# A change to a kernel

A Trainium2 kernel in Tile for eight cores. Each change is traced through the code before it is run; then its result is given, and at the end why.

## The inputs

From the reference program:

~~~python
D_MODEL = 1024
BATCH = 1
SEQ = 512
DEPTH = 1
CHUNK = 64
POOL_WINDOWS = (2, 4, 8, 16)
POOL_GROUPS = len(POOL_WINDOWS)
D_POOL = D_MODEL // 2
POOL_GC = D_POOL // POOL_GROUPS
RWKV_HEAD = 64
D_RWKV = D_MODEL
RWKV_HEADS = D_RWKV // RWKV_HEAD
D_DECAY_LORA = 64
D_AAA_LORA = 64
D_GATE_LORA = 160
D_FF = 4 * D_MODEL
N_BRANCH = 2
D_SHIFTED = 3 * D_RWKV + D_DECAY_LORA + D_AAA_LORA + D_GATE_LORA
D_IN = D_POOL + D_SHIFTED + N_BRANCH * D_MODEL
SHIFT_SPLITS = (D_RWKV, 2 * D_RWKV, 3 * D_RWKV, 3 * D_RWKV + D_DECAY_LORA,
                3 * D_RWKV + D_DECAY_LORA + D_AAA_LORA)
ALPHA = (2 * DEPTH) ** 0.25
BETA = (8 * DEPTH) ** -0.25
LN_EPS = 1e-5
GN_EPS = 64e-5
kernel_name = "hybrid_pool_rwkv7_adaln_deepnorm"
_drawn_inputs = setup_float32
def setup_float32(seed: int = 0) -> dict:
    key = jax.random.key(0)
    ks = jax.random.split(key, 28)
    L = DEPTH
    def nrm(k, shape, scale):
        return jax.random.normal(k, shape, jnp.float32) * scale
    return {
        "x": nrm(ks[0], (BATCH, SEQ, D_MODEL), 1.0),
        "c": nrm(ks[1], (BATCH, D_MODEL), 1.0),
        "w_ada": nrm(ks[2], (L, D_MODEL, 6 * D_MODEL), 0.5 * D_MODEL ** -0.5),
        "b_ada": nrm(ks[3], (L, 6 * D_MODEL), 0.02),
        "w_in": nrm(ks[4], (L, D_MODEL, D_IN), D_MODEL ** -0.5),
        "mu_shift": jax.random.uniform(ks[5], (L, D_SHIFTED), jnp.float32),
        "pool_mix": nrm(ks[6], (L, POOL_GROUPS, POOL_GC, POOL_GC), POOL_GC ** -0.5),
        "pool_scale": 1.0 + nrm(ks[7], (L, D_POOL), 0.1),
        "w_pool_up": nrm(ks[8], (L, D_POOL, D_MODEL), D_POOL ** -0.5),
        "w0": jax.random.uniform(ks[9], (L, D_RWKV), jnp.float32, -4.0, 1.0),
        "w_decay_up": nrm(ks[10], (L, D_DECAY_LORA, D_RWKV), 0.5 * D_DECAY_LORA ** -0.5),
        "a0": nrm(ks[11], (L, D_RWKV), 0.5),
        "w_aaa_up": nrm(ks[12], (L, D_AAA_LORA, D_RWKV), 0.5 * D_AAA_LORA ** -0.5),
        "w_gate_up": nrm(ks[13], (L, D_GATE_LORA, D_RWKV), D_GATE_LORA ** -0.5),
        "k_k": 0.85 + nrm(ks[14], (L, D_RWKV), 0.05),
        "k_a": 1.0 + nrm(ks[15], (L, D_RWKV), 0.05),
        "r_k": nrm(ks[16], (L, RWKV_HEADS, RWKV_HEAD), 0.1),
        "gn_g": 1.0 + nrm(ks[17], (L, D_RWKV), 0.05),
        "gn_b": nrm(ks[18], (L, D_RWKV), 0.02),
        "w_rwkv_up": nrm(ks[19], (L, D_RWKV, D_MODEL), D_RWKV ** -0.5),
        "w_out": nrm(ks[20], (L, D_MODEL, D_MODEL), BETA * D_MODEL ** -0.5),
        "ln1_g": 1.0 + nrm(ks[21], (L, D_MODEL), 0.05),
        "ln1_b": nrm(ks[22], (L, D_MODEL), 0.02),
        "w_ff1": nrm(ks[23], (L, D_MODEL, D_FF), D_MODEL ** -0.5),
        "w_ff2": nrm(ks[24], (L, D_FF, D_MODEL), BETA * D_FF ** -0.5),
        "ln2_g": 1.0 + nrm(ks[25], (L, D_MODEL), 0.05),
        "ln2_b": nrm(ks[26], (L, D_MODEL), 0.02),
    }
def setup_float32(seed=0):
    import zlib
    import numpy as np
    out = dict(_drawn_inputs(seed))
    spreads = {}
    factors = {'w_decay_up': 5.059,
     'k_k': 8.0,
     'k_a': 5.424,
     'gn_g': 7.825,
     'gn_b': 28.394,
     'ln1_b': 2.713,
     'ln2_b': 2.806,
     'pool_scale': 3.348}
    for name, (base, spread) in spreads.items():
        noise = np.random.default_rng([zlib.crc32(name.encode()), seed]).standard_normal(out[name].shape)
        drawn = base * np.exp(spread * noise) if base else spread * noise
        out[name] = __import__('jax').numpy.asarray(drawn.astype(out[name].dtype))
    for name, factor in factors.items():
        out[name] = (out[name] * factor).astype(out[name].dtype)
    return out
def setup_inputs():
    return {k: jnp.asarray(v).astype(jnp.bfloat16) for k, v in setup_float32(0).items()}
~~~

## The kernel

This version passes the check below. Parts that the changes do not touch are left out, as marked.

~~~python
import math
import numpy as np
import concourse.bass as bass
import concourse.tile as tile
from concourse import mybir
AF = mybir.ActivationFunctionType
ALU = mybir.AluOpType
BF = mybir.dt.bfloat16
F32 = mybir.dt.float32
AX = ("core_a", "core_b", "hbm")
GROUPS = [list(range(8))]
ALPHA = 2.0 ** 0.25
LN_EPS = 1e-5
GN_EPS = 64e-5
E05 = math.exp(-0.5)
NBIAS = 8
def input_shard_spec():
    return {
# ... lines 19 to 23 left out
        "w_ff1": (None, None, AX), "w_ff2": (None, AX, None),
    }
def _consts():
    i = np.arange(128)
    same_head = (i[:, None] // 64) == (i[None, :] // 64)
    ident = np.eye(128)
    ones_h = same_head.astype(np.float64)
    cen = ident - same_head / 64.0
# ... lines 32 to 38 left out
    d_ = low & blk(16)
    dT = up & blk(16)
    e1T = up & blk(32) & ~blk(16)
    e2T = up & ~blk(32)
    id2 = (p == f)
# ... lines 44 to 49 stand in the diff
    bf16 = ml_dtypes.bfloat16
    ident_np, cb_np = _consts()
    t_ident = nc.inline_tensor(ident_np.astype(bf16), name="c_ident")
    t_cb = nc.inline_tensor(cb_np.astype(bf16), name="c_cb")
    sm = np.ones((128, 8, 64), np.float32)
    sm[:, :, 0] = 0.0
    inv = np.zeros((8, 4, 64), np.float32)
    for r in range(8):
        for g, w in enumerate((2, 4, 8, 16)):
# ... lines 59 to 65 stand in the diff
        stack = ExitStack()
        cur = [stack.enter_context(tc.sbuf_pool(name="phase_a", bufs=1))]
        def sb(shape, dt=BF, tag=None, bufs=1):
            cnt[0] += 1
            if tag:
                return cur[0].tile(shape, dt, name=f"t{cnt[0]}", tag=tag, bufs=bufs)
            return cur[0].tile(shape, dt, name=f"t{cnt[0]}")
        def kp(shape, dt=BF):
            cnt[0] += 1
            return keep.tile(shape, dt, name=f"k{cnt[0]}")
        def ps(shape, dt=F32):
            cnt[0] += 1
            return pp.tile(shape, dt, name=f"p{cnt[0]}", tag="ps", bufs=8)
        def const(val):
            t = kp([128, 1], F32)
# ... lines 81 to 87 stand in the diff
                    tc.add_manual_dep(d.ins, g.ins.name, mybir.DependencyInfo(mybir.DependencyClass.Sync, mybir.DependencyReason.DATA), reason="load order")
# ... lines 89 to 95 stand in the diff
        prow = sb([128, 128])
        prow2 = sb([128, 128])
        P_.memset(prow[:], 0.0)
        P_.memset(prow2[:], 0.0)
        v1 = lambda n, k: ins[n][0].rearrange("(a c) -> a c", a=k)
        x_own = sb([64, 1024])
# ... lines 102 to 151 stand in the diff
                ld(out=prow2[row:row + 1, :], in_=v1(nm, 1))
            ld(out=prow2[7:8, :], in_=ins["r_k"].rearrange("o h n -> o (h n)"))
# ... lines 154 to 169 stand in the diff
            for h in range(2):
                ld(out=wpu[:, h * 2:h * 2 + 2], in_=ins["w_pool_up"][0][h * 256:(h + 1) * 256].rearrange("(k p) c -> p k c", p=128))
            for w, nm in ((wru, "w_rwkv_up"), (wout, "w_out")):
                for h in range(4):
                    ld(out=w[:, h * 2:h * 2 + 2], in_=ins[nm][0][h * 256:(h + 1) * 256].rearrange("(k p) c -> p k c", p=128))
            for h in range(2):
                ld(out=wf1[:, h * 4:h * 4 + 4], in_=ins["w_ff1"][0][h * 512:(h + 1) * 512].rearrange("(k p) c -> p k c", p=128))
            for h in range(2):
                ld(out=wf2[:, h * 2:h * 2 + 2], in_=ins["w_ff2"][0][h * 256:(h + 1) * 256].rearrange("(k p) c -> p k c", p=128))
        ones_h, cen, j64, onesm = (cb[:, i * 128:(i + 1) * 128] for i in range(4))
        mD, mDT, mE1T, mE2T, mUP, mUPI, mID = (cb[:, 512 + i * 64:512 + (i + 1) * 64] for i in range(7))
        bc8 = lambda m: m.unsqueeze(1).to_broadcast([128, 8, 64])
        c05 = const(0.5)
        c_lneps = const(LN_EPS)
        c_gneps = const(GN_EPS)
        c_nb = const(1e-28 * 2.0 ** 30)
        c_15 = const(15.0 * math.log(2.0))
        def gather(dst, src, pattern, rearr=False):
            with tc.collective(replica_groups=GROUPS, shared_outs=[dst], sems=1) as cc:
                (r,) = cc.sems
                if rearr:
                    inc = cc.remote_dma_broadcast_einops(dst, src, remote_sem=r, rearrange=pattern)
                else:
# ... lines 193 to 198 stand in the diff
        V.tensor_tensor(out=cond[:], in0=ch[:], in1=cT[:], op=ALU.mult)
        def modpart(w, n):
            p = ps([128, 512])
            for j in range(n):
                T_.matmul(p[:, j:j + 1], lhsT=w[:, j * 128:(j + 1) * 128], rhs=cond[:], start=True, stop=True)
            part = sb([128, n], F32)
            g = V.tensor_copy(part[:], p[:, 0:n])
            if n == 16:
# ... lines 207 to 262 stand in the diff
                T_.matmul(pl[:, m, :], lhsT=wlo[:, k, m * 128:(m + 1) * 128], rhs=hown[:, k, :], start=k == 0, stop=k == 7)
        lo = sb([128, 3, 64])
        lt = sb([128, 3, 64], F32)
        lx = sb([128, 3, 64])
        for m in range(3):
            S_.activation(lt[:, m, :], pl[:, m, 15:79], AF.Copy, scale=col(10 + m))
            V.scalar_tensor_tensor(out=lx[:, m, :], in0=pl[:, m, 16:80], scalar=omu[:, 10 + m:11 + m], in1=lt[:, m, :], op0=ALU.mult, op1=ALU.add)
        S_.activation(lo[0:64, 0, :], lx[0:64, 0, :], AF.Tanh)
        V.tensor_copy(lo[64:128, 0, :], lx[64:128, 0, :])
        g_lo = S_.activation(lo[:, 1:3, :], lx[:, 1:3, :], AF.Sigmoid)
        loads2(g_lo)
        loa = sb([128, 8, 192])
        gather(loa[:], lo[:].rearrange("p a b -> p (a b)"), "R p f -> S p R f")
        loa4 = loa[:].rearrange("p r (m t) -> p r m t", m=3)
        HF = (0, 1)
        smask = sb([128, 4, 64], F32)
        P_.memset(smask[:], 1.0)
        P_.memset(smask[:, :, 0:1], 0.0)
# ... lines 281 to 354 stand in the diff
            S_.copy(gsd[:, :, s, :], p[:].rearrange("p (a b) -> p a b", b=64))
        gal = kp([128, 8, 128])
        gather(gal[:], gsd[:].rearrange("p a s t -> p a (s t)"), "R p S f -> S p R f", rearr=True)
        ppo = ps([128, 4, 80])
        for g in range(4):
            for k in range(8):
# ... lines 361 to 366 stand in the diff
            for c in range(4):
                for h in range(2):
                    for i, (l, r) in enumerate(terms):
                        T_.matmul(p[HS[h], c, :], lhsT=l(h, c), rhs=r(h, c), start=i == 0, stop=i == len(terms) - 1)
            return p
        hold = {}
        def hps(dt=F32):
            if dt not in hold:
                hold[dt] = ps([128, 8, 64], dt)
                return hold[dt][:, 0:4, :]
            return hold.pop(dt)[:, 4:8, :]
        tm = lambda t: (lambda h, c: t[HS[h], c, :])
        idm = lambda h, c: ident[HS[h], HS[h]]
        def masked(p, m):
            o = half()
            V.tensor_tensor(out=o[:], in0=p[:], in1=bc4(m), op=ALU.mult)
            return o
        def pmasked(p, m):
            t = evac(p, S_)
            o = half()
            P_.tensor_tensor(out=o[:], in0=t[:], in1=bc4(m), op=ALU.mult)
            return o
        def evac(p, eng, rot=True):
            o = sb([128, 4, 64], tag="ev", bufs=20) if rot else half()
            if eng is S_:
                S_.copy(o[:], p[:])
            else:
                V.tensor_copy(o[:], p[:])
            return o
        VS, SV = (V, S_), (S_, V)
        def trans(hf, src):
            p = hps(BF)
            for c in range(4):
                for h in range(2):
                    T_.transpose(p[HS[h], c, :], src[HS[h], c, :], ident[HS[h], HS[h]])
# ... lines 402 to 454 stand in the diff
        for c in range(8):
            f, q = c // 4, c % 4
            if c < 7:
                for h in range(2):
                    o = pch[HS[h], c, :]
                    T_.matmul(o, lhsT=btt[f][HS[h], q, :], rhs=U0[f][HS[h], q, :], start=True, stop=False)
                    T_.matmul(o, lhsT=ktt[f][HS[h], q, :], rhs=vt[f][HS[h], q, :], start=False, stop=c == 0)
                    if c:
                        T_.matmul(o, lhsT=Gm[f][HS[h], q, :], rhs=Sst[HS[h], c, :], start=False, stop=True)
                V.tensor_copy(Sst[:, c + 1, :], pch[:, c, :])
            for h in range(2):
                o = po[f][HS[h], q, :]
                T_.matmul(o, lhsT=U0[f][HS[h], q, :], rhs=rbT[f][HS[h], q, :], start=True, stop=False)
# ... lines 468 to 473 stand in the diff
        V.tensor_copy(pc2[:], ptr2[:, 0:64])
        col2 = lambda i: pc2[:, i:i + 1]
        rkm = sb([128, 128])
        P_.tensor_scalar(out=rkm[:], in0=ones_h, scalar1=col2(7), scalar2=None, op0=ALU.mult)
        pg = ps([128, 512])
        T_.matmul(pg[:], lhsT=wg[:, 0, :], rhs=loa4[:, :, 1, :], start=True, stop=False)
        T_.matmul(pg[:], lhsT=wg[0:32, 1, :], rhs=loa4[0:32, :, 2, :], start=False, stop=True)
        gs = sb([128, 512])
        S_.copy(gs[:], pg[:])
        gg = sb([128, 512])
        P_.tensor_scalar(out=gg[:], in0=gs[:], scalar1=col2(8), scalar2=None, op0=ALU.mult)
        pb = ps([128, 512])
        bb = []
        for hf in HF:
            rk = half()
            P_.tensor_tensor(out=rk[:], in0=r0[hf][:], in1=k2[hf][:], op=ALU.mult)
            T_.matmul(pb[:, hsl(hf)], lhsT=rkm[:], rhs=fl(rk), start=True, stop=True)
            bv = half()
            V.tensor_tensor(out=fl(bv), in0=pb[:, hsl(hf)], in1=fl(v0[hf]), op=ALU.mult)
            b2 = half()
            P_.tensor_scalar(out=fl(b2), in0=fl(bv), scalar1=col2(9), scalar2=None, op0=ALU.add)
            b3 = half()
            P_.tensor_tensor(out=fl(b3), in0=fl(b2), in1=gs[:, hsl(hf)], op=ALU.mult)
            bb.append(b3)
        of = kp([128, 8, 64])
        oa = kp([128, 8, 64])
        for hf in HF:
            osb = half()
            S_.copy(osb[:], po[hf][:])
            pco = hps()
            T_.matmul(flp(pco), lhsT=cen, rhs=fl(osb), start=True, stop=True)
            osq = half()
            S_.square(osq[:], pco[:])
            pvar = hps()
            T_.matmul(flp(pvar), lhsT=j64, rhs=fl(osq), start=True, stop=True)
            lnv = sb([128, 257], F32, tag="sh", bufs=3)[:, 0:256]
            S_.activation(lnv, flp(pvar), AF.Ln, bias=c_gneps[:])
            rst = half()
            g_rst = S_.activation(fl(rst), lnv, AF.Exp, scale=-0.5)
            y1, y2 = half(), half()
            V.tensor_tensor(out=fl(y1), in0=fl(rst), in1=gg[:, hsl(hf)], op=ALU.mult)
# ... lines 515 to 521 stand in the diff
        V.tensor_scalar(out=g1p[:], in0=mb2[:], scalar1=1.0, scalar2=None, op0=ALU.add)
        gt1 = g1p[:, 0:8]
        sh2 = mb2[:, 8:16]
        sc2 = g1p[:, 16:24]
        gt2 = g1p[:, 24:32]
        A2 = kp([128, 8], F32)
        V.tensor_tensor(out=A2[:], in0=pc2[:, 17:25], in1=sc2, op=ALU.mult)
        B2 = kp([128, 8], F32)
        V.tensor_tensor(out=B2[:], in0=pc2[:, 25:33], in1=sc2, op=ALU.mult)
        B2b = kp([128, 8], F32)
        V.tensor_tensor(out=B2b[:], in0=B2[:], in1=sh2, op=ALU.add)
        s2 = sb([128, 4, 80], F32)
        P_.tensor_tensor(out=s2[:, :, 1:80], in0=u[:, :, 1:80], in1=u[:, :, 0:79], op=ALU.add)
        s4 = sb([128, 4, 80], F32)
        P_.tensor_tensor(out=s4[:, 1:4, 3:80], in0=s2[:, 1:4, 3:80], in1=s2[:, 1:4, 1:78], op=ALU.add)
        s8 = sb([128, 4, 80], F32)
        P_.tensor_tensor(out=s8[:, 2:4, 7:80], in0=s4[:, 2:4, 7:80], in1=s4[:, 2:4, 3:76], op=ALU.add)
        s16 = sb([128, 4, 80], F32)
        P_.tensor_tensor(out=s16[:, 3, 15:80], in0=s8[:, 3, 15:80], in1=s8[:, 3, 7:72], op=ALU.add)
        ms = sb([128, 4, 64], F32)
        for g, t in enumerate((s2, s4, s8, s16)):
            P_.tensor_tensor(out=ms[:, g, :], in0=t[:, g, 16:80], in1=invc[:, g, :], op=ALU.mult)
        mm = sb([128, 4, 64])
        P_.tensor_tensor(out=mm[:], in0=ms[:], in1=u[:, :, 16:80], op=ALU.subtract)
        pmx = hps()
        for g in range(4):
            T_.matmul(pmx[:, g, :], lhsT=pmix[:, g, :], rhs=mm[:, g, :], start=True, stop=True)
        mp = sb([128, 4, 64])
        for g in range(4):
            S_.activation(mp[:, g, :], pmx[:, g, :], AF.Copy, scale=col2(13 + g))
        pyp = ps([128, 8, 64])
        for b in range(8):
            for g in range(4):
                T_.matmul(pyp[:, b, :], lhsT=wpu[:, g, b * 128:(b + 1) * 128], rhs=mp[:, g, :], start=g == 0, stop=g == 3)
        sg = kp([128, 8, 2, 64])
        with tc.issue_after(g_rst.ins):
            S_.activation(sg[:].rearrange("p a s t -> p (a s t)"), gal[:].rearrange("p a f -> p (a f)"), AF.Sigmoid)
        tl2 = tc.keep_in_program_order(S_.preload_act_table_set("natural_log_exp_and_others"))
        yp = kp([128, 8, 64])
        V.tensor_tensor(out=yp[:], in0=pyp[:], in1=sg[:, :, 0, :], op=ALU.mult)
        stack.close()
        stack = ExitStack()
        cur[0] = stack.enter_context(tc.sbuf_pool(name="phase_b", bufs=1, reuse_waits="tile"))
        pyr = ps([128, 8, 64])
        for b in range(8):
            for r in range(8):
                T_.matmul(pyr[:, b, :], lhsT=wru[:, r, b * 128:(b + 1) * 128], rhs=oa[:, r, :], start=r == 0, stop=r == 7)
        yr = sb([128, 8, 64])
        V.tensor_tensor(out=yr[:], in0=pyr[:], in1=sg[:, :, 1, :], op=ALU.mult)
        mi = sb([128, 8, 64])
        V.tensor_tensor(out=mi[:], in0=yr[:], in1=yp[:], op=ALU.add)
        pmo = ps([128, 8, 64])
        for b in range(8):
            for r in range(8):
                T_.matmul(pmo[:, b, :], lhsT=wout[:, r, b * 128:(b + 1) * 128], rhs=mi[:, r, :], start=r == 0, stop=r == 7)
        bcf = lambda a: a.unsqueeze(2).to_broadcast([128, 8, 64])
        bcs = lambda a: a.unsqueeze(1).to_broadcast([128, 8, 64])
# ... lines 579 to 618 left out
        V.tensor_scalar(out=res2[:], in0=x1[:], scalar1=ALPHA, scalar2=None, op0=ALU.mult)
# ... lines 620 to 651 left out
        SY.dma_start(out=outs[0][0].rearrange("(r p) c -> p r c", p=64), in_=ya[:])
        stack.close()
~~~

## The check

Each version is built for the chip and then run in the instruction-level simulator with its race detector on. The run must end, and the outputs must be finite and agree with the reference within bounds. A version can fail by a data race, a semaphore race, a deadlock, NaN or inf, wrong values, a read of memory that it has not written, or a refusal by the build. The simulator fills memory that was never written with NaN and refuses most reads of bytes that still belong to an earlier tile. Tile gives a tile its slot at its first write; tiles of one tag take their slots in the order in which the code first writes them, while other ready work may be reordered; a deadlock over slots is found when the kernel is built. The race detector takes semaphore waits and drains, with what follows from them, as order. Queue order serves between TensorE's matmuls and transposes, except in the row-tile case below; on another engine it does not order a compute instruction's write after an earlier compute instruction's read, whatever the distance. It also counts as data races, when nothing orders them, two engines on one PSUM bank and 32-partition quadrant, reads included; two matmuls from different row tiles of one tiling mode into one bank and quadrant; and two Pool instructions in which different Q7 cores both read or both write the same 16 partitions, the cores being counted from each operand's start partition. A wait on an engine's compute instruction covers its earlier compute instructions. Most reads of SBUF or PSUM bytes last written under another tensor's name are refused, padding included.

## Change 1, to the kernel above

~~~diff
--- before.py
+++ after.py
@@ -44,6 +44,19 @@
     cols = [ones_h, cen, j64, np.ones((128, 128)) / 1024.0]
     cols += [m.astype(np.float64) for m in (d_, dT, e1T, e2T, up, upi, id2)]
     return ident, np.concatenate(cols, axis=1)
+class _Ordered:
+    def __init__(self, tc, eng):
+        self.tc, self.eng, self.on, self.last = tc, eng, False, None
+    def __getattr__(self, name):
+        f = getattr(self.eng, name)
+        def call(*a, **k):
+            r = f(*a, **k)
+            if self.on and hasattr(r, "ins"):
+                if self.last is not None:
+                    self.tc.add_manual_dep(r.ins, self.last.ins.name, mybir.DependencyInfo(mybir.DependencyClass.NoSync, mybir.DependencyReason.DATA), reason="issue order")
+                self.last = r
+            return r
+        return call
 def kernel(tc, ins, outs):
     nc = tc.nc
     import ml_dtypes
@@ -59,7 +72,11 @@
             inv[r, g] = 1.0 / np.minimum(np.arange(64) + r * 64 + 1, w)
     inv = np.concatenate([inv.reshape(8, 256), (np.arange(8) > 0).astype(np.float32)[:, None]], axis=1)
     t_inv = nc.inline_tensor(inv, name="c_inv")
-    V, S_, P_, T_, SY = nc.vector, nc.scalar, nc.gpsimd, nc.tensor, nc.sync
+    P_, SY = nc.gpsimd, nc.sync
+    V, S_, T_ = (_Ordered(tc, e) for e in (nc.vector, nc.scalar, nc.tensor))
+    def ordered(on):
+        for e in (V, S_, T_):
+            e.on = on
     from contextlib import ExitStack
     with tc.sbuf_pool(name="keep", bufs=1) as keep, tc.psum_pool(name="ps", bufs=1) as pp:
         cnt = [0]
@@ -81,7 +98,6 @@
             P_.memset(t[:], val)
             return t
         pid_s = SY.partition_id()
-        pid_v = V.partition_id()
         def after(d, *gates):
             for g in gates:
                 if g is not None:
@@ -89,7 +105,7 @@
             return d
         cT = sb([128, 1])
         SY.dma_start(out=cT[:], in_=ins["c"][0].rearrange("(p o) -> p o", o=1))
-        wada = sb([128, 2048])
+        wada = sb([128, 2048], tag="wa")
         S_.dma_start(out=wada[:], in_=ins["w_ada"][0][:, 0:2048])
         ident = kp([128, 128])
         S_.dma_start(out=ident[:], in_=t_ident[:, :])
@@ -102,50 +118,55 @@
         SY.dma_start(out=x_own[:], in_=ins["x"][0][bass.ds(pid_s * 64, 64), :])
         x_halo = sb([16, 1024])
         SY.dma_start(out=x_halo[:], in_=ins["x"][0][bass.ds((pid_s * 64 + 496) % 512, 16), :])
-        x_sb = sb([128, 4, 1024], tag="xw")
-        xr = ins["x"][0].rearrange("(a p) c -> p a c", p=128)
-        SY.dma_start(out=x_sb[:, 0:2], in_=xr[:, 0:2])
-        SY.dma_start(out=x_sb[:, 2:4], in_=xr[:, 2:4])
         P_.dma_start(out=prow[49:97, :], in_=v1("b_ada", 48))
         P_.dma_start(out=prow[10:12, :], in_=ins["mu_shift"][0][3072:3328].rearrange("(a c) -> a c", a=2))
         P_.dma_start(out=prow[12:13, 0:32], in_=ins["mu_shift"][0:1, 3328:3360])
-        for row, nm in ((3, "w0"), (4, "a0"), (5, "k_k"), (6, "k_a")):
-            P_.dma_start(out=prow[row:row + 1, :], in_=v1(nm, 1))
-        mu3 = ins["mu_shift"][0][0:3072].rearrange("(s c) -> s c", s=3)
-        SY.dma_start(out=prow[0:3, :], in_=mu3[:, bass.ds(pid_s * 128, 128)])
         win = ins["w_in"][0]
         wcols = lambda st, n: win[:, st:st + n].rearrange("(k p) c -> p k c", p=128)
         dcols = lambda st: win[:, bass.ds(pid_s * 128 + st, 128)].rearrange("(k p) c -> p k c", p=128)
         wlo = sb([128, 8, 384])
+        SY.dma_start(out=wlo[:, :, 0:288], in_=wcols(3584, 288))
+        mu3 = ins["mu_shift"][0][0:3072].rearrange("(s c) -> s c", s=3)
+        SY.dma_start(out=prow[0:3, :], in_=mu3[:, bass.ds(pid_s * 128, 128)])
+        for row, nm in ((3, "w0"), (4, "a0"), (5, "k_k"), (6, "k_a")):
+            SY.dma_start(out=prow[row:row + 1, :], in_=v1(nm, 1))
+        invc_ = sb([128, 257], F32)
+        invc = invc_[:, 0:256].rearrange("p (a b) -> p a b", a=4)
+        hm = invc_[:, 256:257]
         wk = sb([128, 8, 128])
         wda = sb([128, 128])
         wr = sb([128, 8, 128])
         wv = sb([128, 8, 128])
         cb = kp([128, 512 + 7 * 64])
         wg = sb([128, 2, 128])
-        invc_ = sb([128, 257], F32)
-        invc = invc_[:, 0:256].rearrange("p (a b) -> p a b", a=4)
-        hm = invc_[:, 256:257]
         wgt = sb([128, 2, 8, 128])
         wpool = sb([128, 8, 512])
         pmix = sb([128, 4, 128])
         wpu = sb([128, 4, 1024])
-        wada2 = sb([128, 4096], tag="xw")
+        wada2 = sb([128, 4096])
         wru = kp([128, 8, 1024])
         wout = kp([128, 8, 1024])
         wf1 = kp([128, 8, 512])
         wf2 = kp([128, 4, 1024])
-        SY.dma_start(out=invc_[:], in_=t_inv[bass.ds(pid_s, 1), :].to_broadcast([128, 257]))
-        SY.dma_start(out=cb[:], in_=t_cb[:, :])
         def loads1(gate):
             def ld(**kw):
                 return after(SY.dma_start(**kw), gate)
-            ld(out=wlo[:, :, 0:288], in_=wcols(3584, 288))
+            ld(out=invc_[:], in_=t_inv[bass.ds(pid_s, 1), :].to_broadcast([128, 257]))
             ld(out=wk[:], in_=dcols(512 + 1024))
             ld(out=wda[0:64, :], in_=ins["w_decay_up"][0])
             ld(out=wda[64:128, :], in_=ins["w_aaa_up"][0])
+            ld(out=cb[:], in_=t_cb[:, :])
+        def loads2(gate):
+            hist = [None, None]
+            def ld(**kw):
+                d = after(SY.dma_start(**kw), gate, hist[-2])
+                hist.append(d)
             ld(out=wv[:], in_=dcols(512 + 2048))
             ld(out=wr[:], in_=dcols(512))
+            for s in range(2):
+                ld(out=wgt[:, s], in_=dcols(3872 + s * 1024))
+            for h in range(2):
+                ld(out=wpool[:, h * 4:h * 4 + 4], in_=win[h * 512:(h + 1) * 512, 0:512].rearrange("(k p) c -> p k c", p=128))
             ld(out=wg[:, 0, :], in_=ins["w_gate_up"][0][0:128])
             ld(out=wg[0:32, 1, :], in_=ins["w_gate_up"][0][128:160])
             for row, nm in ((8, "gn_g"), (9, "gn_b")):
@@ -154,16 +175,6 @@
             ld(out=prow2[13:17, :], in_=v1("pool_scale", 4))
             for row, nm in ((17, "ln1_g"), (25, "ln1_b"), (33, "ln2_g"), (41, "ln2_b")):
                 ld(out=prow2[row:row + 8, :], in_=v1(nm, 8))
-            hist = [gate, gate]
-            for s in range(2):
-                hist.append(after(SY.dma_start(out=wgt[:, s], in_=dcols(3872 + s * 1024)), hist[-2]))
-            for h in range(2):
-                hist.append(after(SY.dma_start(out=wpool[:, h * 4:h * 4 + 4], in_=win[h * 512:(h + 1) * 512, 0:512].rearrange("(k p) c -> p k c", p=128)), hist[-2]))
-        def loads2(gate):
-            hist = [None, None]
-            def ld(**kw):
-                d = after(SY.dma_start(**kw), gate, hist[-2])
-                hist.append(d)
             ld(out=wada2[:, 0:2048], in_=ins["w_ada"][0][:, 2048:4096])
             ld(out=wada2[:, 2048:4096], in_=ins["w_ada"][0][:, 4096:6144])
             ld(out=pmix[:], in_=ins["pool_mix"][0].rearrange("g c d -> c g d"))
@@ -193,6 +204,7 @@
                     inc = cc.remote_dma_broadcast_einops(dst, src, remote_sem=r, repeat=pattern)
                 cc.wait_inc(r, inc, acquire=[dst])
         S_.preload_act_table_set("sigmoid_and_others")
+        ordered(True)
         ch = sb([128, 1], F32)
         S_.activation(ch[:], cT[:], AF.Sigmoid)
         cond = sb([128, 1])
@@ -207,56 +219,58 @@
                 loads1(g)
             allp = sb([128, 8, n], F32)
             gather(allp[:], part[:], "R p f -> S p R f")
+            return allp
+        def modsum(allp, n):
             tot = sb([128, n], F32)
             V.tensor_reduce(out=tot[:], in_=allp[:].rearrange("p r j -> p j r"), axis=mybir.AxisListType.X, op=ALU.add)
             return tot
-        mod1 = modpart(wada, 16)
+        mod1a = modpart(wada, 16)
         P_.memset(wlo[:, :, 288:384], 0.0)
+        pxo = ps([128, 8, 64], BF)
+        pxh = ps([128, 8, 16], BF)
+        for b in range(8):
+            T_.transpose(pxo[:, b, :], x_own[:, b * 128:(b + 1) * 128], ident[0:64, 0:64])
+        for b in range(8):
+            T_.transpose(pxh[:, b, :], x_halo[:, b * 128:(b + 1) * 128], ident[0:16, 0:16])
         ptr = ps([128, 128], BF)
         T_.transpose(ptr[:], prow[:], ident[:])
         pc = kp([128, 128], F32)
         V.tensor_copy(pc[:], ptr[:])
+        xo = kp([128, 8, 64])
+        S_.activation(xo[:], pxo[:], AF.Copy, scale=ALPHA)
         col = lambda i: pc[:, i:i + 1]
         bada = lambda s: pc[:, 49 + 8 * s:49 + 8 * s + 8]
-        sh1 = sb([128, 8], F32)
-        V.tensor_tensor(out=sh1[:], in0=mod1[:, 0:8], in1=bada(0), op=ALU.add)
-        sc1 = sb([128, 8], F32)
-        V.scalar_tensor_tensor(out=sc1[:], in0=mod1[:, 8:16], scalar=1.0, in1=bada(1), op0=ALU.add, op1=ALU.add)
-        pxo = ps([128, 8, 64], BF)
-        pxh = ps([128, 8, 16], BF)
-        for b in range(8):
-            T_.transpose(pxo[:, b, :], x_own[:, b * 128:(b + 1) * 128], ident[0:64, 0:64])
-            T_.transpose(pxh[:, b, :], x_halo[:, b * 128:(b + 1) * 128], ident[0:16, 0:16])
-        hown = sb([128, 8, 80])
-        hh = sb([128, 8, 16])
-        bc16 = lambda a: a.unsqueeze(2).to_broadcast([128, 8, 16])
-        V.tensor_tensor(out=hh[:], in0=pxh[:], in1=bc16(sc1[:]), op=ALU.mult)
-        V.tensor_tensor(out=hh[:], in0=hh[:], in1=bc16(sh1[:]), op=ALU.add)
-        for b in range(8):
-            if b < 3:
-                S_.activation(hown[:, b, 16:80], pxo[:, b, :], AF.Identity, bias=sh1[:, b:b + 1], scale=sc1[:, b:b + 1])
-            else:
-                V.tensor_scalar(out=hown[:, b, 16:80], in0=pxo[:, b, :], scalar1=sc1[:, b:b + 1], scalar2=sh1[:, b:b + 1], op0=ALU.mult, op1=ALU.add)
-        V.tensor_scalar(out=hown[:, :, 0:16], in0=hh[:], scalar1=hm, scalar2=None, op0=ALU.mult)
-        xo = kp([128, 8, 64])
-        S_.activation(xo[:], pxo[:], AF.Copy, scale=ALPHA)
-        hT = sb([128, 8, 512])
-        for pr in range(4):
-            pt = ps([128, 2, 512], BF)
-            for a in range(4):
-                for q in range(2):
-                    cbk = pr * 2 + q
-                    T_.transpose(pt[:, q, a * 128:(a + 1) * 128], x_sb[:, a, cbk * 128:(cbk + 1) * 128], ident[:])
-            for q in range(2):
-                cbk = pr * 2 + q
-                if cbk in (1, 4, 7):
-                    S_.activation(hT[:, cbk, :], pt[:, q, :], AF.Identity, bias=sh1[:, cbk:cbk + 1], scale=sc1[:, cbk:cbk + 1])
-                else:
-                    V.tensor_scalar(out=hT[:, cbk, :], in0=pt[:, q, :], scalar1=sc1[:, cbk:cbk + 1], scalar2=sh1[:, cbk:cbk + 1], op0=ALU.mult, op1=ALU.add)
         omu = sb([128, 16], F32)
         V.tensor_scalar(out=omu[:], in0=pc[:, 0:16], scalar1=-1.0, scalar2=1.0, op0=ALU.mult, op1=ALU.add)
         oka = sb([128, 1], F32)
         V.tensor_scalar(out=oka[:], in0=col(6), scalar1=-1.0, scalar2=1.0, op0=ALU.mult, op1=ALU.add)
+        mod1 = modsum(mod1a, 16)
+        sc1 = sb([128, 8], F32)
+        V.scalar_tensor_tensor(out=sc1[:], in0=mod1[:, 8:16], scalar=1.0, in1=bada(1), op0=ALU.add, op1=ALU.add)
+        sh1 = sb([128, 8], F32)
+        V.tensor_tensor(out=sh1[:], in0=mod1[:, 0:8], in1=bada(0), op=ALU.add)
+        hmod = sb([128, 8, 64])
+        hown = sb([128, 8, 80])
+        hh = sb([128, 8, 16])
+        bc16 = lambda a: a.unsqueeze(2).to_broadcast([128, 8, 16])
+        hTh = [sb([128, 8, 4, 64]) for _ in range(2)]
+        def own(b, act):
+            if act:
+                S_.activation(hmod[:, b, :], pxo[:, b, :], AF.Identity, bias=sh1[:, b:b + 1], scale=sc1[:, b:b + 1])
+            else:
+                V.tensor_scalar(out=hmod[:, b, :], in0=pxo[:, b, :], scalar1=sc1[:, b:b + 1], scalar2=sh1[:, b:b + 1], op0=ALU.mult, op1=ALU.add)
+        for b in range(8):
+            own(b, b % 4 == 3)
+        with tc.collective(replica_groups=GROUPS, shared_outs=[hTh[0][:], hTh[1][:]], sems=2) as cc:
+            incs = [cc.remote_dma_broadcast_einops(hTh[i][:].rearrange("p r k t -> p r (k t)"), hmod[:, i * 4:i * 4 + 4, :].rearrange("p k t -> p (k t)"),
+                                                   remote_sem=cc.sems[i], repeat="R p f -> S p R f") for i in range(2)]
+            for i in range(2):
+                cc.wait_inc(cc.sems[i], incs[i], acquire=[hTh[i][:]])
+        hTk = lambda k: hTh[k // 4][:, :, k % 4, :]
+        V.tensor_tensor(out=hh[:], in0=pxh[:], in1=bc16(sc1[:]), op=ALU.mult)
+        S_.copy(hown[:, :, 16:80], hmod[:])
+        V.tensor_tensor(out=hh[:], in0=hh[:], in1=bc16(sh1[:]), op=ALU.add)
+        V.tensor_scalar(out=hown[:, :, 0:16], in0=hh[:], scalar1=hm, scalar2=None, op0=ALU.mult)
         pl = ps([128, 3, 80])
         for m in range(3):
             for k in range(8):
@@ -281,74 +295,67 @@
         def proj(w):
             p = ps([128, 512])
             for k in range(8):
-                T_.matmul(p[:], lhsT=w[:, k, :], rhs=hT[:, k, :], start=k == 0, stop=k == 7)
+                T_.matmul(p[:], lhsT=w[:, k, :], rhs=hTk(k), start=k == 0, stop=k == 7)
             return p
         flp = lambda t: t.rearrange("p a b -> p (a b)")
         fl = lambda t: t[:].rearrange("p a b -> p (a b)")
         half = lambda dt=BF: sb([128, 4, 64], dt)
         hsl = lambda hf: slice(hf * 256, hf * 256 + 256)
-        def shifted(w, i):
-            p = proj(w)
-            res = []
-            for hf in HF:
-                t = sb([128, 257], F32, tag="sh", bufs=3)
-                if hf == 0:
-                    P_.memset(t[:, 0:1], 0.0)
-                    S_.activation(t[:, 1:257], p[:, 0:256], AF.Copy, scale=col(i))
-                else:
-                    S_.activation(t[:, 0:256], p[:, 255:511], AF.Copy, scale=col(i))
-                o = half()
-                V.scalar_tensor_tensor(out=fl(o), in0=p[:, hsl(hf)], scalar=omu[:, i:i + 1], in1=t[:, 0:256], op0=ALU.mult, op1=ALU.add)
-                res.append(o)
-            return res
-        def both(fn):
-            return [fn(hf) for hf in HF]
-        k0 = shifted(wk, 1)
-        ksq = both(lambda hf: half())
-        kk = both(lambda hf: half())
+        VEC = lambda n, dt=BF: [[half(dt) for _ in HF] for _ in range(n)]
+        def shift_a(p, i, hf):
+            t = sb([128, 257], F32, tag="sh", bufs=6)
+            if hf == 0:
+                P_.memset(t[:, 0:1], 0.0)
+                S_.activation(t[:, 1:257], p[:, 0:256], AF.Copy, scale=col(i))
+            else:
+                S_.activation(t[:, 0:256], p[:, 255:511], AF.Copy, scale=col(i))
+            return t
+        def shift_v(p, t, i, hf, o):
+            V.scalar_tensor_tensor(out=fl(o), in0=p[:, hsl(hf)], scalar=omu[:, i:i + 1], in1=t[:, 0:256], op0=ALU.mult, op1=ALU.add)
+        k0, v0, r0, ksq, kk, sa, am, km, k2, E3, rinv, rim, kkn, at, bn, bt, kt, rt, bp, kq, dP = VEC(21)
+        sgz, L = VEC(2, F32)
+        E1 = [sb([128, 4, 65]) for _ in HF]
+        for hf in HF:
+            P_.memset(E1[hf][:, :, 0:1], 1.0)
+        pk = proj(wk)
+        for hf in HF:
+            t = shift_a(pk, 1, hf)
+            shift_v(pk, t, 1, hf, k0[hf])
         for hf in HF:
             S_.activation(fl(ksq[hf]), fl(k0[hf]), AF.Square, scale=col(5))
-            P_.tensor_scalar(out=fl(kk[hf]), in0=fl(k0[hf]), scalar1=col(5), scalar2=None, op0=ALU.mult)
-        v0 = shifted(wv, 2)
+            V.tensor_scalar(out=fl(kk[hf]), in0=fl(k0[hf]), scalar1=col(5), scalar2=None, op0=ALU.mult)
         pz = ps([128, 512])
         T_.matmul(pz[:], lhsT=wda[0:64, :], rhs=loa4[0:64, :, 0, :], start=True, stop=True)
         pa = ps([128, 512])
         T_.matmul(pa[:], lhsT=wda[64:128, :], rhs=loa4[64:128, :, 0, :], start=True, stop=True)
-        sgz, sa, L, am, km, k2 = ([half(d) for _ in HF] for d in (F32, BF, F32, BF, BF, BF))
-        for hf in HF:
-            S_.activation(fl(sgz[hf]), pz[:, hsl(hf)], AF.Sigmoid, bias=col(3))
+        pn = ps([128, 512])
+        for hf in HF:
+            T_.matmul(pn[:, hsl(hf)], lhsT=ones_h, rhs=fl(ksq[hf]), start=True, stop=True)
+        S_.activation(fl(sgz[0]), pz[:, hsl(0)], AF.Sigmoid, bias=col(3))
+        S_.activation(fl(sa[0]), pa[:, hsl(0)], AF.Sigmoid, bias=col(4))
+        S_.activation(fl(sgz[1]), pz[:, hsl(1)], AF.Sigmoid, bias=col(3))
+        S_.activation(fl(sa[1]), pa[:, hsl(1)], AF.Sigmoid, bias=col(4))
+        for hf in HF:
             V.tensor_tensor_scan(out=fl(L[hf]), data0=fl(smask), data1=fl(sgz[hf]), initial=0.0, op0=ALU.mult, op1=ALU.add)
-        for hf in HF:
-            S_.activation(fl(sa[hf]), pa[:, hsl(hf)], AF.Sigmoid, bias=col(4))
-        tl = tc.keep_in_program_order(S_.preload_act_table_set("natural_log_exp_and_others"))
-        r0 = shifted(wr, 0)
-        E1, E3, rinv, rim, kkn, at, bn, bt, kt, rt, bp, kq, dP = ([None, None] for _ in range(13))
-        pn = ps([128, 512])
-        for hf in HF:
-            T_.matmul(pn[:, hsl(hf)], lhsT=ones_h, rhs=fl(ksq[hf]), start=True, stop=True)
-        for hf in HF:
-            lnn = sb([128, 257], F32, tag="sh", bufs=3)[:, 0:256]
-            E1[hf] = sb([128, 4, 65])
-            P_.memset(E1[hf][:, :, 0:1], 1.0)
-            E3[hf], rinv[hf] = half(), half()
-            with tc.issue_after(tl.ins):
-                S_.activation(lnn, pn[:, hsl(hf)], AF.Ln, bias=c_nb[:], scale=2.0 ** 30)
-                S_.activation(fl(rinv[hf]), lnn, AF.Exp, bias=c_15[:], scale=-0.5)
-                S_.activation(fl(E3[hf]), fl(L[hf]), AF.Exp, scale=E05)
-                S_.activation(E1[hf][:, :, 1:65], L[hf][:], AF.Exp, scale=-E05)
-            P_.tensor_scalar(out=fl(am[hf]), in0=fl(sa[hf]), scalar1=-1.0, scalar2=None, op0=ALU.mult)
+            V.tensor_scalar(out=fl(am[hf]), in0=fl(sa[hf]), scalar1=-1.0, scalar2=None, op0=ALU.mult)
             V.tensor_scalar(out=fl(km[hf]), in0=fl(sa[hf]), scalar1=col(6), scalar2=oka[:], op0=ALU.mult, op1=ALU.add)
             V.tensor_tensor(out=fl(k2[hf]), in0=fl(k0[hf]), in1=fl(km[hf]), op=ALU.mult)
-            for d in (rim, kkn, at, bn, bt, kt, rt, bp, kq, dP):
-                d[hf] = half()
+        S_.preload_act_table_set("natural_log_exp_and_others")
+        pv = proj(wv)
+        pr = proj(wr)
+        for hf in HF:
+            lnn = sb([128, 257], F32, tag="sh", bufs=6)[:, 0:256]
+            S_.activation(lnn, pn[:, hsl(hf)], AF.Ln, bias=c_nb[:], scale=2.0 ** 30)
+            S_.activation(fl(rinv[hf]), lnn, AF.Exp, bias=c_15[:], scale=-0.5)
+            S_.activation(fl(E3[hf]), fl(L[hf]), AF.Exp, scale=E05)
+            S_.activation(E1[hf][:, :, 1:65], L[hf][:], AF.Exp, scale=-E05)
             V.tensor_scalar(out=fl(rim[hf]), in0=fl(rinv[hf]), scalar1=1e12, scalar2=None, op0=ALU.min)
             V.tensor_tensor(out=fl(kkn[hf]), in0=fl(kk[hf]), in1=fl(rim[hf]), op=ALU.mult)
             V.tensor_tensor(out=fl(bn[hf]), in0=fl(kkn[hf]), in1=fl(am[hf]), op=ALU.mult)
             V.tensor_tensor(out=bt[hf][:], in0=bn[hf][:], in1=E3[hf][:], op=ALU.mult)
             V.tensor_tensor(out=at[hf][:], in0=kkn[hf][:], in1=E1[hf][:, :, 0:64], op=ALU.mult)
-            V.tensor_tensor(out=kt[hf][:], in0=k2[hf][:], in1=E3[hf][:], op=ALU.mult)
-            V.tensor_tensor(out=rt[hf][:], in0=r0[hf][:], in1=E1[hf][:, :, 1:65], op=ALU.mult)
         bc4 = lambda m: m.unsqueeze(1).to_broadcast([128, 4, 64])
+        ordered(False)
         gsd = sb([128, 8, 2, 64])
         for s in range(2):
             p = proj(wgt[:, s])
@@ -361,6 +368,7 @@
                 T_.matmul(ppo[:, g, :], lhsT=wpool[:, k, g * 128:(g + 1) * 128], rhs=hown[:, k, :], start=k == 0, stop=k == 7)
         u = sb([128, 4, 80], F32)
         S_.copy(u[:], ppo[:])
+        ordered(True)
         HS = (slice(0, 64), slice(64, 128))
         def pairs(hf, terms, dt=F32):
             p = hps(dt)
@@ -402,53 +410,104 @@
             return p
         def stage(terms, engs, rot=True):
             return [evac(pairs(hf, terms(hf)), engs[hf], rot) for hf in HF]
-        abT, DT, D, E1T, E2T, FT = ([None, None] for _ in range(6))
-        for hf in HF:
-            p = pairs(hf, [(tm(bt[hf]), tm(at[hf]))])
-            DT[hf] = masked(p, mDT)
-            abS = evac(p, S_)
-            p = pairs(hf, [(tm(at[hf]), tm(bt[hf]))])
-            D[hf] = masked(p, mD)
-            FT[hf], E1T[hf], E2T[hf] = half(), half(), half()
+        DT, D, E1T, E2T, FT, P2, ID8, P4, Nn, NT, N2, MT, Gm = VEC(13)
+        def vadd(o, p, other):
+            V.tensor_tensor(out=o[:], in0=p[:], in1=other, op=ALU.add)
+            return o
+        def vmask(o, p, m):
+            V.tensor_tensor(out=o[:], in0=p[:], in1=bc4(m), op=ALU.mult)
+            return o
+        for hf in HF:
+            p1 = pairs(hf, [(tm(bt[hf]), tm(at[hf]))])
+            p2 = pairs(hf, [(tm(at[hf]), tm(bt[hf]))])
+            vmask(DT[hf], p1, mDT)
+            abS = evac(p1, S_)
+            vmask(D[hf], p2, mD)
             P_.tensor_tensor(out=FT[hf][:], in0=DT[hf][:], in1=bc4(mID), op=ALU.add)
             P_.tensor_tensor(out=E1T[hf][:], in0=abS[:], in1=bc4(mE1T), op=ALU.mult)
             P_.tensor_tensor(out=E2T[hf][:], in0=abS[:], in1=bc4(mE2T), op=ALU.mult)
-        vt = [evac(trans(hf, v0[hf]), S_, False) for hf in HF]
-        D2 = stage(lambda f: [(tm(DT[f]), tm(D[f]))], VS)
-        D2T = stage(lambda f: [(tm(D[f]), tm(DT[f]))], SV)
-        akT = [masked(pairs(hf, [(tm(kt[hf]), tm(at[hf]))]), mUP) for hf in HF]
-        D4 = stage(lambda f: [(tm(D2T[f]), tm(D2[f]))], VS)
-        D4T = stage(lambda f: [(tm(D2[f]), tm(D2T[f]))], SV)
-        P2T = stage(lambda f: [(idm, tm(FT[f])), (tm(D2[f]), tm(FT[f]))], VS)
-        att = [evac(trans(hf, at[hf]), S_, False) for hf in HF]
-        ID8 = []
-        for hf in HF:
-            p = pairs(hf, [(tm(D4T[hf]), tm(D4[hf]))])
-            o = half()
-            V.tensor_tensor(out=o[:], in0=p[:], in1=bc4(mID), op=ALU.add)
-            ID8.append(o)
-        P4T = stage(lambda f: [(idm, tm(P2T[f])), (tm(D4[f]), tm(P2T[f]))], SV)
-        for hf in HF:
-            PTb = E1[hf][:, :, 64:65].to_broadcast([128, 4, 64])
-            P_.tensor_tensor(out=bp[hf][:], in0=bt[hf][:], in1=PTb, op=ALU.mult)
-            P_.tensor_tensor(out=kq[hf][:], in0=kt[hf][:], in1=PTb, op=ALU.mult)
-            P_.tensor_tensor(out=dP[hf][:], in0=bc4(mID), in1=PTb, op=ALU.mult)
-        akv = [evac(pairs(hf, [(tm(akT[hf]), tm(vt[hf]))]), S_, False) for hf in HF]
-        N = stage(lambda f: [(tm(P4T[f]), tm(ID8[f]))], VS)
-        NT = stage(lambda f: [(tm(ID8[f]), tm(P4T[f]))], SV)
-        rbT = [pmasked(pairs(hf, [(tm(bt[hf]), tm(rt[hf]))]), mUPI) for hf in HF]
-        X1 = stage(lambda f: [(tm(E1T[f]), tm(N[f]))], VS)
-        btt = [evac(trans(hf, bp[hf]), S_, False) for hf in HF]
-        N2 = stage(lambda f: [(idm, tm(N[f])), (tm(NT[f]), tm(X1[f]))], SV)
-        N2T = stage(lambda f: [(idm, tm(NT[f])), (tm(X1[f]), tm(NT[f]))], VS)
-        ktt = [evac(trans(hf, kq[hf]), S_, False) for hf in HF]
-        X2 = stage(lambda f: [(tm(E2T[f]), tm(N2[f]))], VS)
-        rkT = [pmasked(pairs(hf, [(tm(kt[hf]), tm(rt[hf]))]), mUPI) for hf in HF]
-        MT = stage(lambda f: [(idm, tm(N2T[f])), (tm(X2[f]), tm(N2T[f]))], SV)
-        W1 = stage(lambda f: [(tm(MT[f]), tm(att[f]))], VS, False)
-        U0 = stage(lambda f: [(tm(MT[f]), tm(akv[f]))], SV, False)
-        Gm = stage(lambda f: [(idm, tm(dP[f])), (tm(W1[f]), tm(btt[f]))], VS, False)
-        QT = stage(lambda f: [(idm, tm(rt[f])), (tm(W1[f]), tm(rbT[f]))], SV, False)
+        tv = [shift_a(pv, 2, hf) for hf in HF]
+        D2, D2T, D4, D4T, X1, N2T, X2, W1, U0, QT, vt, akT, att, akv, btt, ktt, rbT, rkT = ([None, None] for _ in range(18))
+        for f in HF:
+            pA = pairs(f, [(tm(DT[f]), tm(D[f]))])
+            pB = pairs(f, [(tm(D[f]), tm(DT[f]))])
+            D2[f] = evac(pA, V)
+            D2T[f] = evac(pB, S_)
+        for f in HF:
+            V.tensor_tensor(out=kt[f][:], in0=k2[f][:], in1=E3[f][:], op=ALU.mult)
+        for f in HF:
+            pA = pairs(f, [(tm(D2T[f]), tm(D2[f]))])
+            pB = pairs(f, [(tm(D2[f]), tm(D2T[f]))])
+            pC = pairs(f, [(idm, tm(FT[f])), (tm(D2[f]), tm(FT[f]))])
+            D4[f] = evac(pA, V)
+            D4T[f] = evac(pB, S_)
+            S_.copy(P2[f][:], pC[:])
+        for f in HF:
+            shift_v(pv, tv[f], 2, f, v0[f])
+        for f in HF:
+            pA = pairs(f, [(tm(D4T[f]), tm(D4[f]))])
+            pB = pairs(f, [(idm, tm(P2[f])), (tm(D4[f]), tm(P2[f]))])
+            vadd(ID8[f], pA, bc4(mID))
+            S_.copy(P4[f][:], pB[:])
+        tr = [shift_a(pr, 0, f) for f in HF]
+        for f in HF:
+            pA = pairs(f, [(tm(P4[f]), tm(ID8[f]))])
+            pB = pairs(f, [(tm(ID8[f]), tm(P4[f]))])
+            V.tensor_copy(Nn[f][:], pA[:])
+            S_.copy(NT[f][:], pB[:])
+        akp = [pairs(f, [(tm(kt[f]), tm(at[f]))]) for f in HF]
+        vtp = [trans(f, v0[f]) for f in HF]
+        for f in HF:
+            pA = pairs(f, [(tm(E1T[f]), tm(Nn[f]))])
+            X1[f] = evac(pA, V)
+            vt[f] = evac(vtp[f], S_, False)
+        for f in HF:
+            akT[f] = vmask(half(), akp[f], mUP)
+        for f in HF:
+            pA = pairs(f, [(tm(NT[f]), tm(X1[f]))])
+            pB = pairs(f, [(idm, tm(NT[f])), (tm(X1[f]), tm(NT[f]))])
+            vadd(N2[f], pA, Nn[f][:])
+            N2T[f] = evac(pB, S_)
+        for f in HF:
+            PTb = E1[f][:, :, 64:65].to_broadcast([128, 4, 64])
+            P_.tensor_tensor(out=bp[f][:], in0=bt[f][:], in1=PTb, op=ALU.mult)
+            P_.tensor_tensor(out=dP[f][:], in0=bc4(mID), in1=PTb, op=ALU.mult)
+            P_.tensor_tensor(out=kq[f][:], in0=kt[f][:], in1=PTb, op=ALU.mult)
+        atp = [trans(f, at[f]) for f in HF]
+        avp = [pairs(f, [(tm(akT[f]), tm(vt[f]))]) for f in HF]
+        for f in HF:
+            pA = pairs(f, [(tm(E2T[f]), tm(N2[f]))])
+            X2[f] = evac(pA, V)
+            att[f] = evac(atp[f], S_, False)
+            akv[f] = evac(avp[f], S_, False)
+        for f in HF:
+            shift_v(pr, tr[f], 0, f, r0[f])
+            V.tensor_tensor(out=rt[f][:], in0=r0[f][:], in1=E1[f][:, :, 1:65], op=ALU.mult)
+        for f in HF:
+            pA = pairs(f, [(tm(X2[f]), tm(N2T[f]))])
+            vadd(MT[f], pA, N2T[f][:])
+        bpp = [trans(f, bp[f]) for f in HF]
+        kpp = [trans(f, kq[f]) for f in HF]
+        for f in HF:
+            btt[f] = evac(bpp[f], S_, False)
+        for f in HF:
+            pA = pairs(f, [(tm(MT[f]), tm(att[f]))])
+            pB = pairs(f, [(tm(MT[f]), tm(akv[f]))])
+            W1[f] = evac(pA, V, False)
+            U0[f] = evac(pB, S_, False)
+        rbp = [pairs(f, [(tm(bt[f]), tm(rt[f]))]) for f in HF]
+        rkp = [pairs(f, [(tm(kt[f]), tm(rt[f]))]) for f in HF]
+        for f in HF:
+            ktt[f] = evac(kpp[f], S_, False)
+        for f in HF:
+            pA = pairs(f, [(tm(W1[f]), tm(btt[f]))])
+            vadd(Gm[f], pA, dP[f][:])
+        for f in HF:
+            rbT[f] = vmask(half(), rbp[f], mUPI)
+            t = evac(rkp[f], S_)
+            rkT[f] = half()
+            P_.tensor_tensor(out=rkT[f][:], in0=t[:], in1=bc4(mUPI), op=ALU.mult)
+        QT = [evac(pairs(f, [(idm, tm(rt[f])), (tm(W1[f]), tm(rbT[f]))]), S_, False) for f in HF]
         Sst = sb([128, 8, 64])
         po = [hps(), hps()]
         pch = ps([128, 7, 64])
@@ -468,6 +527,7 @@
                 T_.matmul(o, lhsT=vt[f][HS[h], q, :], rhs=rkT[f][HS[h], q, :], start=False, stop=c == 0)
                 if c:
                     T_.matmul(o, lhsT=Sst[HS[h], c, :], rhs=QT[f][HS[h], q, :], start=False, stop=True)
+        ordered(False)
         ptr2 = ps([128, 128], BF)
         T_.transpose(ptr2[:], prow2[:], ident[:])
         pc2 = kp([128, 64], F32)
@@ -515,7 +575,7 @@
             V.tensor_tensor(out=y2[:], in0=pco[:], in1=y1[:], op=ALU.mult)
             V.tensor_tensor(out=of[:, hf * 4:hf * 4 + 4, :], in0=y2[:], in1=bb[hf][:], op=ALU.add)
         gather(oa[:], of[:], "R p S f -> S p R f", rearr=True)
-        mod2 = modpart(wada2, 32)
+        mod2 = modsum(modpart(wada2, 32), 32)
         mb2 = kp([128, 32], F32)
         V.tensor_tensor(out=mb2[:], in0=mod2[:], in1=pc[:, 65:97], op=ALU.add)
         g1p = kp([128, 32], F32)
~~~

### Trace

1. The diff in order.
 - `_Ordered` wraps V, S_ and T_ and, while on, links each instruction to the previous one by a NoSync edge.
 - `pid_v` goes; `wada` gets tag "wa"; `x_sb` and tag "xw" go, so `wada2` stands alone.
 - `wlo`, `mu3` and the prow rows load early; `invc_` and `cb` move into `loads1`; `wv`, `wr`, `wgt`, `wpool`, `wg` and the prow2 rows move into `loads2`.
 - `modpart` is split from `modsum`.
 - Each core modulates its own tokens into `hmod`; a two-semaphore collective fills `hTh`, which replaces `hT`.
 - The projection and decay part is rewritten ("sh" goes to 6 buffers), and so is the triangular solve (tags "ps", "ev").
 - `mod2` uses `modsum(modpart(...))`.

2. The wrapper. `add_manual_dep(r.ins, self.last.ins.name, ...)` has the argument order of `after`, where `d.ins` depends on `g.ins.name`; so the newer instruction follows the older. `self.last` always belongs to an earlier line, so the edges point backwards and make no cycle among themselves. `eng is S_` in `evac` still compares the same wrapper object. `g_lo`, `g_rst` and `g` still carry `.ins`, since the call returns `r`. Is data order lost because the edges are NoSync? They are added besides the tracked dependencies; `hh` written and then read on V is still a tracked read after write.

3. Load moves. `prow` and `prow2` are memset before their DMAs, which are traced later on the same tiles. `prow` rows 0:3, 3..6, 10:12, 12 and 49:97 are all traced before `T_.transpose(ptr[:], prow[:]...)`. `prow2` rows load in `loads2`, long before `ptr2`. `hm` is read in the `hown[:, :, 0:16]` line, after `loads1` has traced `invc_`. `cb` is first read through `ones_h` at `pn`. `wlo` columns 0:288 come from DMA and 288:384 from the memset, so `pl` at m=2 (256:384) is covered. In `loads2`, `hist[-2]` starts as None, None; each load waits on the load two before it and on `g_lo`, which needs none of these loads. No cycle appears.

4. `hmod`. Loop b=0: V writes `hmod[:, 0, :]`; b=3 and b=7 go to S_; all eight blocks are written. V and S_ read the one bank of `pxo` (1024 bytes per partition), a pair that Tile serializes. `pxh` is another tile and so another bank. `hown[:, :, 16:80]` copies `hmod` and 0:16 comes from `hh`, which covers all 80 columns before `pl`.

5. The collective. `hTh[i]` is [128,8,4,64], viewed as [128,8,256]; the source `hmod[:, i*4:i*4+4, :]` is [128,256]: the ranks of the pattern that `loa` uses. For i=0 blocks 0..3, for i=1 blocks 4..7. Could one half's increments satisfy the other's wait? Each half has its own `cc.sems[i]` and its own `incs[i]`, and both waits acquire their own tile. Is a source overwritten in flight? Nothing writes `hmod` afterwards. `hTk(5)` is `hTh[1][:, :, 1, :]`, tokens r*64+t with block 5, which agrees with `x_own` starting at `pid_s * 64`. The rhs is [128,8,64] into 512 columns, like `loa4[:, :, 1, :]` into `pg`.

6. Name counts. `VEC(21)` unpacks 21 names (k0 to dP), `VEC(13)` unpacks 13 (DT to Gm), and the None list unpacks 18 (D2 to rkT). Every later reader (`r0`, `k2`, `v0`, `vt`, `rkT`, `QT`) has a writer before it.

7. PSUM slots, 8 of tag "ps". Could the imposed order make a matmul wait for a bank whose last reader comes later in a chain? Up to `pn` there are nine tiles: p, pxo, pxh, ptr, pl, pk, pz, pa, pn; the first six are read out earlier in program order. Across the gate section `pv` and `pr` stay live, with the two `wgt` banks and `ppo`, whose readers are unchained S_ copies of available data. In the solve one bank holds two halves. First trip: hf=0 p1,p2 in one bank, hf=1 in a second. Middle: pC of f=0 and pA of f=1 share a bank; `S_.copy(P2[f]...)` of f=0 is traced before that pA is written, which Tile orders. At `vtp`: pr, akp, vtp, then X1's bank, four. At `rkp`: kpp, rbp, rkp, three. Eight is never reached, so every wait points at an earlier reader.

8. Pairing parity. F32 calls: 4, 4, 6, 4, 4, 2, 2, 4, 2, 2, 2, 4, 2, 2, 2, 2, total 48, even; BF calls: 8, even. So `po` takes both halves of one new bank. Does `start=True` in one half break the other's sum? The PSUM page of the Trainium skill says such a start clears written bits over bank and quadrant, not data. In `pairs` the terms of one (c,h) are consecutive, so no other group is open; in the chunk loop each `po` group finishes before the next, and `pch` is another bank. Heads 0 and 1 write quadrants 0-1 and 2-3, so their row tiles never meet in a quadrant. `pz` and `pa`, row tiles 0 and 64, are separate tiles.

9. Rotating SBUF. "ev" uses: abS 2, D2/D2T 4, D4/D4T 4, X1 2, N2T 2, X2 2, rkp copy 2: 18 under 20 slots, so no wrap. "sh" uses: k 2, lnn 2, tv 2 fill six; tr takes the two k slots, whose readers `shift_v(pk, ...)` are long past. The hf=0 tile writes 0:1 and 1:257 before 0:256 is read; hf=1 writes exactly 0:256.

10. Algebra. Old `N2` was idm·N plus NT,X1; now the product plus `Nn`. `MT` is product plus `N2T`; `Gm` product plus `dP`; each equals the former idm term. `kt` is written before `akp` and `kq`, and `rt` before `rbp` and `QT`. `am` moves to V with the same scalar.

11. Legality. Each `vadd` and `vmask` has one PSUM input and one SBUF input, both starting at partition 0. The Trainium skill's VectorE page ties hangs to SBUF inputs starting in different quadrants; none do. Pool touches SBUF only: `rkT` reads the S_ copy `t`, not the bank. New Pool operands all start at partition 0 with 128 partitions, so the cores keep their own rows.

12. Space. `wada2` keeps the 8 KiB of "xw", `hTh` replaces the 8 KiB of `hT`, and growth is `hmod` 1 KiB, three "sh" buffers of about 1 KiB and a few halves of 512 bytes. Growth is small.

13. Weighing. No fault was followed to a failure. The riskiest new access is the matmuls' read of `hTh` filled by remote cores; `cc.wait_inc(cc.sems[i], incs[i], acquire=[hTh[i][:]])` closes it. The remaining doubt is the long forced order against slots, which the counts leave clear. The forecast is a pass.

Verdict before the run: it passes the check (chance of passing: 77 in 100).

### Result

The version was refused by the build.

~~~text
AssertionError: In a pool, same tags must have the same bufs, align_bytes and offset, but bufs 3 != 6 or align_bytes 32 != 32 or offset None != None for sh
~~~

## Trying a fix

The message says that one pool holds tag `sh` with two values of `bufs`, 3 and 6; the alignment, 32, and the offset, None, agree. The change wrote `bufs=6` in `shift_a` and in `lnn`, replacing the old `shifted` and `lnn` at 3. A third user stands after the diff's solve, in the output loop over `HF`: `lnv = sb([128, 257], F32, tag="sh", bufs=3)[:, 0:256]`, untouched. `stack.close()` comes only after `yp`, so `lnv` is still in the pool `phase_a`, where the first `sh` tile was made with 6. One repair is to give every `sh` line one number. Raising `lnv` to 6 keeps the deeper rotation that the change wants; lowering the others would undo it. All printed `ev` and `ps` requests agree at 20 and 8, and `wa` has one user.

~~~diff
--- before.py
+++ after.py
@@ -567,5 +567,5 @@
             pvar = hps()
             T_.matmul(flp(pvar), lhsT=j64, rhs=fl(osq), start=True, stop=True)
-            lnv = sb([128, 257], F32, tag="sh", bufs=3)[:, 0:256]
+            lnv = sb([128, 257], F32, tag="sh", bufs=6)[:, 0:256]
             S_.activation(lnv, flp(pvar), AF.Ln, bias=c_gneps[:])
             rst = half()
~~~

All printed `sh` requests now say 6, so the assertion closes. `lnv` makes uses 9 and 10 of the tag, after two each for k, `lnn`, `tv` and `tr`; the slots' earlier readers all stand before it. The patch adds no bytes beyond the six buffers already asked for. The risk is a fault that the refusal hid: `pv` and `pr` hold their banks through much of the ordered solve, which is safe if later tiles take any free slot. Chance of passing: 75 in 100.

The patched version was refused by the build.

~~~text
ValueError: Not enough space for pool "phase_a" with 158.15625 kb per partition, max_allocated=0 in MemoryType.SB. There was 148.46875 kb per partition left
Pool allocated at kernel.py:84
~~~

### A second try, on top of the first

The first cause held and its patch closed it; the space fault behind it now shows. Pool `phase_a` asks for 158.15625 KiB with 148.46875 left: 9.6875 KiB short. Recounting the change: `hmod` adds 1 KiB, three `sh` buffers about 3, and twelve more 512-byte halves add 6 (`P2`, `P4`, `Nn`, `NT`, `N2` and `MT`, formerly in `ev`). `wada2` and `hTh` cost what "xw" and `hT` did. Step 12 missed the halves' total. A repair has to free 9.6875 KiB. `loads2` starts after `g_lo`, when `wada` (4 KiB) and `wlo` (6 KiB) have had their last printed reads, in `modpart` and `pl`. Putting `wgt` on `wa` saves 4, and one tag for `wlo` and `wada2` saves 6: 10 in all, without touching the buffers that the new order uses.

~~~diff
--- before.py
+++ after.py
@@ -125,5 +125,5 @@
         wcols = lambda st, n: win[:, st:st + n].rearrange("(k p) c -> p k c", p=128)
         dcols = lambda st: win[:, bass.ds(pid_s * 128 + st, 128)].rearrange("(k p) c -> p k c", p=128)
-        wlo = sb([128, 8, 384])
+        wlo = sb([128, 8, 384], tag="xw")
         SY.dma_start(out=wlo[:, :, 0:288], in_=wcols(3584, 288))
         mu3 = ins["mu_shift"][0][0:3072].rearrange("(s c) -> s c", s=3)
@@ -140,9 +140,9 @@
         cb = kp([128, 512 + 7 * 64])
         wg = sb([128, 2, 128])
-        wgt = sb([128, 2, 8, 128])
+        wgt = sb([128, 2, 8, 128], tag="wa")
         wpool = sb([128, 8, 512])
         pmix = sb([128, 4, 128])
         wpu = sb([128, 4, 1024])
-        wada2 = sb([128, 4096])
+        wada2 = sb([128, 4096], tag="xw")
         wru = kp([128, 8, 1024])
         wout = kp([128, 8, 1024])
~~~

The pool falls to 148.15625 KiB, 0.3125 below what is left. Each later tile is first written in `loads2`, after every reader of the earlier one, as `x_sb` and `wada2` once shared "xw"; its loads already depend on `g_lo`, so no wait points forward. `wgt` and `wada2` are written whole. The margin is thin, and a slot deadlock from the ordered solve or a race could still show, since the scheduler has not yet been reached. Chance of passing: 74 in 100.

The patched version passed the check.

The pass confirms that one depth for "sh" ends the refusal and that the two shared tags make the pool fit; it was not run on a chip. The patch cures the fault for the check and gives up no part of the change, since `g_lo` already gated the `wgt` and `wada2` loads. The second forecast's "since the scheduler has not yet been reached" is unproven: no printed message says at which stage the space is counted.

## Why change 1 failed

In one pool, requests with one tag must have equal `bufs`, alignment and offset; the rule comes from the first message. Before the change each printed "sh" request, `lnv` included, gave the same depth, so nothing could clash.

The second rule is one of space: a pool's tiles must fit together in what the other pools leave. A tag costs its depth times its largest tile. Here a tile for which `sb` gets no tag has a name of its own, and so a place of its own until the pool closes. Earlier, twelve more of the solve's intermediates were rotating "ev" tiles, in slots that were counted anyway. Named halves took those twelve over while "ev" kept its depth; `hmod` and the three "sh" buffers added the rest.

On a chip. The build refuses this version, so no program exists and nothing reaches a chip.

The trace in hindsight. Step 9 went wrong. It says '"sh" uses: k 2, lnn 2, tv 2 fill six; tr takes the two k slots', and stops at the changed lines, leaving out the two `lnv` requests in the unchanged loop. Step 1 noted '"sh" goes to 6 buffers' as if for every user. Reading each `tag="sh"` up to `stack.close()` would have shown the clash.

Step 12 was wrong as well: it ends with "Growth is small" and sets no total against the room in the pool. The run with only `lnv` mended was refused for space. Its "a few halves" are twelve, 6 KiB of a growth of about 10. Counting them would have raised the doubt.

To carry over. When a change alters the `bufs` of a tagged tile, look up every other request for that tag in the same pool, in unchanged lines too, up to the point where the pool closes. When it adds tiles or buffers to a pool, or moves tiles out of a rotating tag, add up the bytes of the pool and set them against the room left.
